# A change to a kernel

A Trainium2 kernel in Tile. Each change is traced through the code before it is run; then its result is given, and at the end why.

## The inputs

From the reference program:

~~~python
D_MODEL = 1024
BATCH = 1
SEQ = 2048
DEPTH = 1
HEAD_DIM = 64
MIX_WIDTH = D_MODEL
FOX_HEADS = (MIX_WIDTH // 2) // HEAD_DIM
SWA_Q_HEADS = (MIX_WIDTH // 2) // HEAD_DIM
SWA_KV_HEADS = 2
SWA_GROUP = SWA_Q_HEADS // SWA_KV_HEADS
WINDOW = 128
Q_BLOCK = 128
ROPE_THETA = 10000.0
RMS_EPS = 1e-6
FOX_W = FOX_HEADS * HEAD_DIM
SWA_W = SWA_Q_HEADS * HEAD_DIM
SWA_KV_W = SWA_KV_HEADS * HEAD_DIM
IN_SIZES = (FOX_W, FOX_W, FOX_W, FOX_HEADS, FOX_W, SWA_W, SWA_KV_W, SWA_KV_W, SWA_W)
IN_WIDTH = FOX_W * 4 + FOX_HEADS + SWA_W * 2 + SWA_KV_W * 2
kernel_name = "hybrid_fox_swa_sink_parallel_heads"
_drawn_inputs = setup_inputs
def setup_inputs(seed: int = 0) -> dict:
    key = jax.random.key(seed)
    ks = jax.random.split(key, 12)
    x = jax.random.normal(ks[0], (BATCH, SEQ, D_MODEL), jnp.float32)
    c = jax.random.normal(ks[1], (BATCH, D_MODEL), jnp.float32)
    positions = jnp.broadcast_to(jnp.arange(SEQ, dtype=jnp.int32)[None, :], (BATCH, SEQ))
    w_ada = jax.random.normal(ks[2], (DEPTH, D_MODEL, 3 * D_MODEL), jnp.float32) * (0.5 * D_MODEL ** -0.5)
    b_ada = jax.random.normal(ks[3], (DEPTH, 3 * D_MODEL), jnp.float32) * 0.02
    g_pre = 1.0 + 0.1 * jax.random.normal(ks[4], (DEPTH, D_MODEL), jnp.float32)
    w_in = jax.random.normal(ks[5], (DEPTH, D_MODEL, IN_WIDTH), jnp.float32) * D_MODEL ** -0.5
    b_fgate = jax.random.uniform(ks[6], (DEPTH, FOX_HEADS), jnp.float32, 1.0, 4.0)
    sinks = jax.random.normal(ks[7], (DEPTH, SWA_Q_HEADS), jnp.float32)
    w_out = jax.random.normal(ks[8], (DEPTH, MIX_WIDTH, D_MODEL), jnp.float32) * MIX_WIDTH ** -0.5
    g_post = 1.0 + 0.1 * jax.random.normal(ks[9], (DEPTH, D_MODEL), jnp.float32)
    return {"x": x, "c": c, "positions": positions, "w_ada": w_ada, "b_ada": b_ada,
            "g_pre": g_pre, "w_in": w_in, "b_fgate": b_fgate, "sinks": sinks,
            "w_out": w_out, "g_post": g_post}
def setup_inputs(seed=0):
    import zlib
    import numpy as np
    out = dict(_drawn_inputs(seed))
    spreads = {}
    factors = {'sinks': 8.0}
    for name, (base, spread) in spreads.items():
        noise = np.random.default_rng([zlib.crc32(name.encode()), seed]).standard_normal(out[name].shape)
        drawn = base * np.exp(spread * noise) if base else spread * noise
        out[name] = __import__('jax').numpy.asarray(drawn.astype(out[name].dtype))
    for name, factor in factors.items():
        out[name] = (out[name] * factor).astype(out[name].dtype)
    return out
~~~

## The kernel

This version passes the check below. Parts that the changes do not touch are left out, as marked.

~~~python
import math
from contextlib import ExitStack
import concourse.bass as bass
import concourse.tile as tile
from concourse import mybir
from concourse.bass_isa import ReduceOp
from concourse.masks import make_identity
from concourse._compat import with_exitstack
F32 = mybir.dt.float32
F16 = mybir.dt.float16
BF16 = mybir.dt.bfloat16
I32 = mybir.dt.int32
# ... lines 13 to 15 left out
P = 128
S = 2048
D = 1024
KT = D // P
NB = S // P
CH = 512
NCH = S // CH
# ... lines 23 to 26 left out
VB = P + 8
# ... lines 28 to 35 left out
def hybrid_layer(
    ctx: ExitStack,
# ... lines 38 to 51 left out
):
    nc = tc.nc
    V, A, G, PE, SP = nc.vector, nc.scalar, nc.gpsimd, nc.tensor, nc.sync
    xs, os_ = x[0], out[0]
    w_ada0, w_in0, w_out0 = w_ada[0], w_in[0], w_out[0]
    DRAM = bass.MemoryType.DRAM
    PSUM = bass.MemoryType.PSUM
    dram = ctx.enter_context(tc.tile_pool(name="dram", bufs=1, space=DRAM))
    bkx = ExitStack()
    ps_bk = bkx.enter_context(tc.tile_pool(name="ps_bk", bufs=1, space=PSUM, reuse_waits="tile"))
    psx = ExitStack()
    ps_x = psx.enter_context(tc.tile_pool(name="ps_x", bufs=5, space=PSUM, reuse_waits="tile"))
    const = ctx.enter_context(tc.tile_pool(name="const", bufs=1))
    small = ctx.enter_context(tc.tile_pool(name="small", bufs=4))
    o_d = [dram.tile([CH, D], F32, name=f"o_d{t}") for t in range(NCH)]
    z_d = dram.tile([KT, P, S], F32, name="z_d")
# ... lines 68 to 74 left out
    def rsqrt_mean(dst, ss, n):
        v = sm(n, "rs_v")
        V.tensor_scalar(v[:], ss, 1.0 / D, EPS, op0=ALU.mult, op1=ALU.add)
        y = sm(n, "rs_y")
        h = small.tile([P, n], I32, tag="rs_h", name="rs_h")
        V.tensor_scalar(h[:], v[:].bitcast(I32), 1, None, op0=ALU.logical_shift_right)
        V.tensor_scalar(y[:].bitcast(I32), h[:], -1, 0x5F3759DF, op0=ALU.mult, op1=ALU.add)
        V.tensor_scalar(v[:], v[:], -0.5, None, op0=ALU.mult)
        for it in range(3):
            t = sm(n, "rs_t")
            if n == 1:
                V.scalar_tensor_tensor(t[:], y[:], y[:], v[:], op0=ALU.mult, op1=ALU.mult)
            else:
                V.tensor_tensor(t[:], y[:], y[:], op=ALU.mult)
                V.tensor_tensor(t[:], t[:], v[:], op=ALU.mult)
            y2 = dst if it == 2 else sm(n, "rs_y")
            V.scalar_tensor_tensor(y2[:], t[:], 1.5, y[:], op0=ALU.add, op1=ALU.mult)
            y = y2
    def root_scale(dst, ss):
        h = small.tile([P, 1], I32, tag="rs_h", name="sc_h")
# ... lines 95 to 100 stand in the diff
    wpq = right.enter_context(tc.tile_pool(name="wpq", bufs=1, side="right"))
    mxp = right.enter_context(tc.tile_pool(name="mxp", bufs=3, side="right"))
    early = ExitStack()
    def early_pool(name, bufs):
        return early.enter_context(tc.tile_pool(name=name, bufs=bufs, side="right", reuse_waits="tile"))
    xin, hst, vbw = early_pool("xin", 4), early_pool("hst", 3), early_pool("vbw", 1)
# ... lines 107 to 113 stand in the diff
    wmx = const.tile([P, 32], F32, name="wmx")
    wmt = [const.tile([P, 32], F32, name=f"wmt{n}") for n in range(2)]
    V.memset(wmx[:], 0.0)
    Gp = const.tile([P, KT], F32, name="Gp")
    Shp = const.tile([P, KT], F32, name="Shp")
    ident = const.tile([P, P], F32, name="ident")
    identh = const.tile([P, P], F16, name="identh")
    lift = const.tile([P, 1], F32, name="lift")
    pfl = const.tile([P, 1], F32, name="pfl")
    csum = const.tile([P, 8, NB], F32, name="csum")
    dmask = const.tile([P, P], BF16, name="dmask")
    triu = const.tile([P, P], F32, name="triu")
    ones = const.tile([P, P], F32, name="ones")
    sil = const.tile([P, KT], F32, name="sil")
    kf = const.tile([P, 1], F32, name="kf")
    mxs = const.tile([P, 4], F32, name="mxs")
# ... lines 130 to 134 left out
    wsc = const.tile([P, KT], F32, name="wsc")
# ... lines 136 to 141 left out
    held, order_ = set(), [0, 1, 2]
# ... lines 143 to 155 left out
    def after(n, f):
        late.append([n, f])
# ... lines 158 to 165 left out
    def w_load(key, pieces, eng=None):
        width = VB if key == "vb" else P
        raw = (vbw if key == "vb" else wpool).tile([P, KT, width], F32, tag="wraw", name=f"wr_{key}")
        o = 0
        for col0, n in pieces:
            (eng or G).dma_start(raw[:, :, o:o + n], w_in0[:, col0:col0 + n].rearrange("(k p) n -> p k n", p=P))
            o += n
        wq[key] = [raw]
    def w_max(key):
# ... lines 175 to 178 left out
        def put():
            G.dma_start(md[:].rearrange("(b j) o -> b (j o)", b=4),
                    mt[:].rearrange("(b r) j -> b r j", b=4)[:, 0, :])
            wq[key].append(md)
        if lag[0]:
            after(lag[0], put)
        else:
            put()
    def w_back(key):
        mxr = mxp.tile([P, P], F32, tag="mxr", name="mxr")
        G.dma_start(mxr[:], wq[key].pop().rearrange("p o -> (p o)").partition_broadcast(P))
        wq[key].append(mxr)
    def w_scale(key):
        floor = key[:2] == "qk"
        raw, mxr = wq[key]
        if key in first:
# ... lines 195 to 205 left out
        wq[key] = [raw, pw, sw]
    def w_high(key):
        raw, pw, sw = wq[key]
        width = VB if key == "vb" else P
        pool = vbw if key == "vb" else wpq if key[0] in "qk" else wpool
        whl = pool.tile([P, 2, KT, width], F16, tag="whl", name=f"wh_{key}")
        A.activation(whl[:, 0], raw[:], AF.Identity, scale=sw[:])
        wq[key].append(whl)
    def w_low(key, part, parts=2):
        raw, pw, sw, whl = wq[key]
        ks = slice(KT * part // parts, KT * (part + 1) // parts)
        V.scalar_tensor_tensor(whl[:, 1, ks], raw[:, ks], sw[:], whl[:, 0, ks], op0=ALU.mult, op1=ALU.subtract)
        if part == parts - 1:
# ... lines 219 to 225 left out
    scl, isc, czs, kaps = {}, {}, {}, {}
    def col(name):
        return const.tile([P, 1], F32, name=name)
    def w_done(key):
        kind, j = key[:2], key[2:]
        pw = pws[key]
        if kind == "qk":
# ... lines 233 to 243 left out
        else:
            czs[key] = col(f"cz_{key}")
            V.tensor_scalar(czs[key][:], pw[:], pH[:], 2.0 ** -29, op0=ALU.mult, op1=ALU.mult)
            n = int(j) + (4 if kind == "zb" else 0)
            V.tensor_tensor(fac8[:, n:n + 1], kaps["vb" if kind == "zb" else f"va{j}"][:], czs[key][:], op=ALU.mult)
    def pieces(key):
# ... lines 250 to 252 left out
        if kind == "qk":
            return [(OFF_QA + j * 64, 64), (OFF_KA + j * 64, 64)]
        return [({"qb": OFF_QB, "kb": OFF_KB, "va": OFF_VA, "za": OFF_ZA, "zb": OFF_ZB}[kind] + j * P, P)]
    def proj_units(key, ci, evac):
        st_ = {}
        def unit(k):
            if k == 0:
                st_[0] = bank(True)
            whl, ps = wq[key], bk[st_[0]][:]
            for n, (a, b) in enumerate(((0, 0), (0, 1), (1, 0))):
                PE.matmul(ps, whl[:, a, k, :], hT[ci][:, b, k, :],
                          start=(k == 0 and n == 0), stop=(k == KT - 1 and n == 2))
            if k == KT - 1:
                evac(ps, lambda: release(st_[0]))
        return [lambda k=k: unit(k) for k in range(KT)]
    def value_units(key, ci, dst):
        st_ = {}
        def unit(n_):
            if n_ == 0:
                st_[0] = bank(True)
            whl, ps = wq[key], bk[st_[0]][:]
            u = n_ // 2
            for k in range(4 * (n_ % 2), 4 * (n_ % 2) + 4):
                for n, (a, b) in enumerate(((0, 0), (1, 0), (0, 1))):
                    PE.matmul(ps[:, u * P:(u + 1) * P], hT[ci][:, a, k, u * P:(u + 1) * P], whl[:, b, k, :],
                              start=(k == 0 and n == 0), stop=(k == KT - 1 and n == 2))
            if n_ == 7:
                hi, lo = dst()
                pv4 = ps.rearrange("p (t h d) -> p t h d", t=4, h=2)
                after(1, lambda: A.activation(hi, pv4, AF.Copy, scale=PS_SCALE))
                def low():
                    for h in range(2):
                        V.scalar_tensor_tensor(lo[:, :, h], pv4[:, :, h], PS_SCALE, hi[:, :, h],
                                               op0=ALU.mult, op1=ALU.subtract)
                    release(st_[0])
                after(2, low)
# ... lines 289 to 295 stand in the diff
                if lag[0]:
                    after(lag[0], store)
                else:
                    store()
            def store():
                G.dma_start(z_d[kt, :, ci * CH:(ci + 1) * CH], t[:])
# ... lines 302 to 308 stand in the diff
        else:
            xt[t] = (xlate["pool"] if t >= 12 else xin).tile([P, D], F32, tag="xt", name=f"xt{t}")[:]
        SP.dma_start(xt[t], xs[t * P:(t + 1) * P, :])
    def squares(ci, us=range(4)):
        if ci not in rstd:
            rstd[ci] = sm(4, "ss"), sm(4, "rst")
        for u in us:
            junk = hst.tile([P, D], BF16, tag="junk", name="junk", bufs=1)
            A.activation(junk[:], xt[ci * 4 + u], AF.Square, accum_out=rstd[ci][0][:, u:u + 1])
    def root(ci):
        ss, rst = rstd[ci]
        rsqrt_mean(rst, ss[:], 4)
    def normal(ci, us=range(4)):
        for u in us:
            t, r = ci * 4 + u, rstd[ci][1][:, u:u + 1]
            if ci == 0 or (ci == 1 and u % 2):
                A.activation(xt[t], xt[t], AF.Copy, scale=r)
            else:
                V.tensor_scalar(xt[t], xt[t], r, None, op0=ALU.mult)
    def turn(ci, k):
        px = ps_x.tile([P, CH], F32, tag="x", name="px")
        for u in range(4):
            PE.transpose(px[:, u * P:(u + 1) * P], xt[ci * 4 + u][:, k * P:(k + 1) * P], ident[:])
        hf = hst.tile([P, CH], F32, tag="hf", name="hf")
        hi, lo = hT[ci][:, 0, k, :], hT[ci][:, 1, k, :]
        high = k % 2 == 0 if ci else k in (0, 4)
        def scaled():
            for dst in ([hi] if high else []) + [hf[:]]:
                A.activation(dst, px[:], AF.Identity, scale=Gp[:, k:k + 1], bias=Shp[:, k:k + 1])
        def split():
            if not high:
                V.tensor_copy(hi, hf[:])
            V.tensor_tensor(lo, hf[:], hi, op=ALU.subtract)
        return scaled, split
    def turn_x(ci, k):
        scaled, split = turn(ci, k)
        after(1, scaled)
        after(2, split)
    def spread(g):
        gr, gc = slice(32 * g, 32 * g + 32), slice(g * CH, (g + 1) * CH)
        for r in range(4):
            rr = slice(32 * r, 32 * r + 32)
            SP.dma_start(cosT[rr, gc], cs_[gr, :])
            SP.dma_start(sinT[rr, gc], (sp_ if r % 2 else sn_)[gr, :])
    start = ExitStack()
    st = start.enter_context(tc.tile_pool(name="start", bufs=1, reuse_waits="tile"))
    wad = start.enter_context(tc.tile_pool(name="wad", bufs=8, reuse_waits="tile"))
    with tc.manual_schedule():
        rows = st.tile([P, P], F32, name="rows")
        posi = st.tile([P, CH], I32, name="posi")
        ifr = st.tile([P, 1], F32, name="ifr")
        A.dma_start(ifr[:], inv_freq)
        for g in range(4):
            A.dma_start(posi[32 * g:32 * g + 32, :], positions[0, g * CH:(g + 1) * CH].partition_broadcast(32))
# ... lines 363 to 365 left out
        SP.dma_start(rows[0:8], c[0].rearrange("(k p) -> k p", p=P))
        SP.dma_start(rows[8:16], g_pre[0].rearrange("(k p) -> k p", p=P))
        SP.dma_start(rows[16:40], b_ada[0].rearrange("(k p) -> k p", p=P))
        wa = {}
        def load_ada(half, k):
            wa[half, k] = wad.tile([P, D], F32, tag="wa", name=f"wa{half}{k}")
            SP.dma_start(wa[half, k][:], w_ada0[k * P:(k + 1) * P, half * D:(half + 1) * D])
# ... lines 373 to 375 left out
        for key in first[:2]:
            w_load(key, pieces(key))
        G.dma_start(snk[:], sinks[0].partition_broadcast(P))
        G.dma_start(bfg[:], b_fgate[0].partition_broadcast(P))
        V.tensor_copy(identh[:], ident[:])
        PE.transpose(bk[0][:, :P], rows[:], ident[:])
        cols = st.tile([P, 40], F32, name="cols")
        V.tensor_copy(cols[:], bk[0][:, :40])
        th = st.tile([P, KT], F32, name="th")
        A.activation(th[:], cols[:, 0:8], AF.Tanh, scale=0.5)
        hc = st.tile([P, KT], F32, name="hc")
        V.tensor_scalar(hc[:], cols[:, 0:8], 0.5, None, op0=ALU.mult)
        V.scalar_tensor_tensor(sil[:], th[:], 1.0, hc[:], op0=ALU.add, op1=ALU.mult)
        silb = st.tile([P, KT, 32], F32, name="silb")
        V.tensor_copy(silb[:], sil[:].unsqueeze(2).broadcast_to([P, KT, 32]))
        sel = st.tile([P, P], F32, name="sel")
# ... lines 392 to 395 left out
        arow = [st.tile([P, D], F32, name=f"arow{n}") for n in range(2)]
# ... lines 397 to 402 left out
        def ada_row(half, n):
            A.activation(arow[half][:, n * CH:(n + 1) * CH], pm[half][n][:], AF.Copy)
# ... lines 405 to 412 left out
        zero = st.tile([P, 2 * P], F32, name="zero")
        V.memset(zero[:], 0.0)
        bm1 = st.tile([P, 2 * P], F32, name="bm1")
        G.affine_select(bm1[:], zero[:], [[-1, 2 * P]], ALU.is_ge, NEG, base=P, channel_multiplier=1)
        G.affine_select(bmask[:], bm1[:], [[1, 2 * P]], ALU.is_ge, NEG, base=-1, channel_multiplier=-1)
        dm32 = st.tile([P, P], F32, name="dm32")
        G.affine_select(dm32[:], zero[:, :P], [[-1, P]], ALU.is_ge, NEG, base=0, channel_multiplier=1)
        G.affine_select(triu[:], ones[:], [[1, P]], ALU.is_ge, 0.0, base=0, channel_multiplier=-1)
        ang = st.tile([P, CH], F32, name="ang")
        kh = st.tile([P, CH], F32, name="kh")
        kl = st.tile([P, CH], F32, name="kl")
# ... lines 424 to 430 left out
        V.tensor_tensor(kl[:], kl[:], kh[:], op=ALU.subtract)
        rest, parts = TWO_PI, []
        for _ in range(3):
            e = math.floor(math.log2(rest))
            q = 2.0 ** (e - 11)
            part = math.floor(rest / q) * q
            parts.append(part)
            rest -= part
        for part in parts:
            for kk in (kh, kl):
                V.scalar_tensor_tensor(ang[:], kk[:], -part, ang[:], op0=ALU.mult, op1=ALU.add)
# ... lines 442 to 446 left out
        A.activation(sp_[:], ang[:], AF.Sin)
        V.scalar_tensor_tensor(kh[:], ang[:], -1.0, ang[:], op0=ALU.mult, op1=ALU.max)
        V.tensor_scalar(kh[:], kh[:], -1.0, math.pi / 2, op0=ALU.mult, op1=ALU.add)
        A.activation(cs_[:], kh[:], AF.Sin)
        A.activation(sn_[:], sp_[:], AF.Copy, scale=-1.0)
        A.activation(dmask[:], dm32[:], AF.Copy)
        def col8(name):
            return st.tile([P, KT], F32, name=name)
# ... lines 455 to 458 left out
        w_load("zb0", pieces("zb0"), SP)
        for t in range(4, 8):
            load_x(t)
        w_load("zb1", pieces("zb1"), SP)
        for k in range(0, KT, 2):
            ada_two(1, k)
        mx3 = st.tile([P, 3], F32, name="mx3")
        for n, key in enumerate(first[:2]):
            V.tensor_reduce(mx3[:, n:n + 1], wq[key][0][:], axis=AX.XY, op=ALU.max, apply_absolute_value=True)
        def over_all(cols_, dst, name):
            n = cols_.shape[1]
            PE.transpose(bk[0][0:n, 0:P], cols_, ident[:])
            m = st.tile([n, 1], F32, name=f"m{name}")
            V.tensor_reduce(m[:], bk[0][0:n, 0:P], axis=AX.X, op=ALU.max)
            d = st.tile([n, n], F32, name=f"d{name}")
# ... lines 474 to 477 left out
        for n, key in enumerate(first[:2]):
# ... lines 479 to 494 left out
        pre = st.tile([P, 1], F32, name="pre")
# ... lines 496 to 505 left out
        rm = st.tile([P, 2], F32, name="rm")
# ... lines 507 to 509 left out
        rmx = st.tile([P, 1], F32, name="rmx")
# ... lines 511 to 518 left out
        bm = st.tile([P, 1], F32, name="bm")
# ... lines 520 to 522 left out
        ipH = st.tile([P, 1], F32, name="ipH")
# ... lines 524 to 542 left out
        for key in ("kb", "vb"):
# ... lines 544 to 547 left out
    def open_fox():
# ... lines 549 to 552 left out
        fxv = right.enter_context(tc.tile_pool(name="fxv", bufs=1, side="right", reuse_waits="tile"))
        vt = fx["vt"] = fxv.tile([P, NB, 8, VW], F16, name="vt")
        fx["lk"] = fxv.tile([P, 3, NB], F16, name="lk")
        fx["lq"] = [fxv.tile([P, 2, 4], F16, name=f"lq{n}") for n in range(2)]
        fx["cst"] = cst = fxv.tile([P, 2, XR], F16, name="cst")
# ... lines 558 to 565 left out
    def swa_pool(name, bufs, **kw):
        return swa.enter_context(tc.tile_pool(name=name, bufs=bufs, reuse_waits="tile", **kw))
    op_ = swa_pool("op", 3)
    onp = swa_pool("onp", 2)
    stp = swa_pool("stp", 2)
# ... lines 571 to 574 left out
    xlate["pool"] = xlx.enter_context(tc.tile_pool(name="xlate", bufs=4, reuse_waits="tile"))
    fl = fap.tile([P, NB, 8], F32, name="fl")
    kst = [kvp.tile([P, 2, S], F16, name=f"kst{g}") for g in range(2)]
    vb = kvp.tile([P, NB, 2, P], F16, name="vb")
    turn_lag = [0]
    def evac_rope(ci, finish, pool):
        cols_ = slice(ci * CH, (ci + 1) * CH)
        def evac(ps, free):
            qf = swt.tile([P, CH], F32, tag="qf", name="qf")
            qs = swt.tile([P, CH], F32, tag="qs", name="qs")
            qc = op_.tile([P, CH], F32, tag="tz", name="qc")
            stg = (pool or abp).tile([P, 2, CH], F16, tag="st", name="stb")
            def copy():
                A.activation(qf[:], ps, AF.Copy, scale=PS_SCALE)
                for r in range(4):
                    SP.dma_start(qs[32 * r:32 * r + 32, :], qf[32 * (r ^ 1):32 * (r ^ 1) + 32, :])
            def cos():
                V.scalar_tensor_tensor(qc[:], ps, PS_SCALE, cosT[:, cols_], op0=ALU.mult, op1=ALU.mult)
                free()
            def low():
                V.tensor_tensor(stg[:, 1, :], qc[:], stg[:, 0, :], op=ALU.subtract)
                finish(stg)
            after(1, copy)
            after(2, cos)
            d = turn_lag[0]
            after(5 + d, lambda: G.tensor_tensor(qs[:], qs[:], sinT[:, cols_], op=ALU.mult))
            after(6 + d, lambda: V.tensor_tensor(qc[:], qc[:], qs[:], op=ALU.add))
            after(7 + d, lambda: A.activation(stg[:, 0, :], qc[:], AF.Copy))
            after(8 + d, low)
        return evac
    def kb_units(ci):
        cols_ = slice(ci * CH, (ci + 1) * CH)
        def finish(stg):
            for g in range(2):
                for h in range(2):
                    SP.dma_start(kst[g][64 * h:64 * h + 64, :, cols_], stg[64 * g:64 * g + 64, :, :])
        return proj_units("kb", ci, evac_rope(ci, finish, stp))
    def vb_units(ci):
        st_ = {}
        def unit(n_):
# ... lines 615 to 618 left out
            ps = bk[st_[u // 2]][:, o:o + VB]
            for k in range(4 * (n_ % 2), 4 * (n_ % 2) + 4):
                for n, (a, b) in enumerate(((0, 0), (1, 0), (0, 1))):
                    PE.matmul(ps, hT[ci][:, a, k, u * P:(u + 1) * P], whl[:, b, k, :],
                              start=(k == 0 and n == 0), stop=(k == KT - 1 and n == 2))
            if n_ % 4 == 3:
                t0, n = 4 * ci + 2 * (u // 2), st_[u // 2]
                ps2 = bk[n][:, 0:2 * VB].rearrange("p (t c) -> p t c", t=2)
                def high():
                    for h in range(2):
                        A.activation(vb[:, t0:t0 + 2, h, 0:64], ps2[:, :, 64 * h:64 * h + 64], AF.Copy, scale=PS_SCALE)
                def low():
                    for h in range(2):
                        V.scalar_tensor_tensor(vb[:, t0:t0 + 2, h, 64:128], ps2[:, :, 64 * h:64 * h + 64], PS_SCALE,
                                               vb[:, t0:t0 + 2, h, 0:64], op0=ALU.mult, op1=ALU.subtract)
# ... lines 634 to 636 left out
                after(1, high)
                after(2, low)
        return [lambda n=n: unit(n) for n in range(8)]
    def gates():
# ... lines 641 to 644 left out
        def logs():
            A.activation(na, na, AF.Exp)
            A.activation(na, na, AF.Ln, bias=1.0)
# ... lines 648 to 670 left out
        after(1, logs)
        after(3, total)
        after(4, sums)
# ... lines 674 to 678 left out
    class Pair:
# ... lines 680 to 694 left out
        def maxima(self):
            key = f"qb{self.j}"
            snk2 = snk[:, 2 * self.j:2 * self.j + 2]
            self.sm_ = sws.tile([P, 2, 2, 2 * P + 1], F32, tag="ss", name="sm_")
            m = sm(4, "b_m")
            self.nb = sm(4, "b_nb")
            for e, (i, k0, nk) in enumerate(self.blocks):
                w = nk * P
                G.tensor_copy(self.sm_[:, e, :, w:w + 1], snk2.unsqueeze(2))
                for h in range(2):
                    V.tensor_tensor_reduce(self.sm_[:, e, h, :w], self.pss[:, h, e * 2 * P:e * 2 * P + w],
                                           bmask[:, 2 * P - w:], scale=scl[key][:], scalar=snk2[:, h:h + 1],
                                           op0=ALU.add, op1=ALU.max, accum_out=m[:, 2 * e + h:2 * e + h + 1])
                V.tensor_scalar(self.nb[:, 2 * e:2 * e + 2], m[:, 2 * e:2 * e + 2], -1.0, LIFT,
                                op0=ALU.mult, op1=ALU.add)
        def exps(self):
            self.rs = sm(4, "b_rs")
            for e, (i, k0, nk) in enumerate(self.blocks):
                for h in range(2):
                    p, c = self.sm_[:, e, h, :nk * P + 1], slice(2 * e + h, 2 * e + h + 1)
                    A.activation(p, p, AF.Exp, bias=self.nb[:, c], accum_out=self.rs[:, c])
        def split(self):
            n = self.nt * P
            m = 8 * self.j + self.i // 2
            part = [ring[(2 * m + a) % 3] for a in range(2)]
            self.ptt = ptp.tile([P, 2, 8, P], F16, tag="pt", name="ptb")
# ... lines 721 to 724 left out
            cuts = [(p, [t[:, at * P:at * P + k * p.shape[2]].rearrange("p (k c) -> p k c", k=k) for t in part])
                    for p, at, k in cuts]
            def high():
                for p, (hi, lo) in cuts:
                    A.activation(hi, p, AF.Copy)
                SP.dma_start_transpose(self.ptt[:, 0, 0:self.nt, :], part[0][:, 0:n])
            def low():
                for p, (hi, lo) in cuts:
                    V.tensor_tensor(lo, p, hi, op=ALU.subtract)
                SP.dma_start_transpose(self.ptt[:, 1, 0:self.nt, :], part[1][:, 0:n])
                self.rinv = sm(4, "b_ri")
                V.reciprocal(self.rinv[:], self.rs[:])
            after(1, high)
            after(2, low)
        def pv(self):
# ... lines 740 to 748 left out
            def out_():
                on = onp.tile([P, 2, P], F32, tag="on", name="on")
                V.tensor_tensor(on[:].rearrange("p e (h d) -> p (e h) d", h=2), po[:],
                                self.rinv[:].unsqueeze(2).broadcast_to([P, 4, 64]), op=ALU.mult)
                G.dma_start(o_d[i // 4][(i % 4) * P:(i % 4 + 2) * P, (4 + j) * P:(5 + j) * P]
                            .rearrange("(e p) c -> p e c", p=P), on[:])
            after(1, out_)
    pkeys, punits = [], []
    def add(key, us):
        if key not in pkeys and key not in ("kb", "vb"):
            at = len(punits) - (24 if key[:2] == "za" else 0)
            leads = (46, 36, 26, 15, 11, 8, 7, 5) if key[:2] in ("va", "zb") else (46, 36, 26, 14, 9, 6, 4, 3)
            fs = (lambda: w_load(key, pieces(key)), lambda: w_max(key), lambda: w_back(key), lambda: w_scale(key),
                  lambda: w_high(key), lambda: w_low(key, 0), lambda: w_low(key, 1), lambda: w_done(key))
            for n, f in enumerate(fs):
                if key == "zb0":
                    if n >= 3:
                        events.setdefault(n + 9, []).append(f)
                elif key == "zb1":
                    if n >= 3:
                        events.setdefault((18, 20, 22, 24, 25)[n - 3], []).append(f)
                else:
                    events.setdefault(max(at - leads[n], n), []).append(f)
        if key not in pkeys:
            pkeys.append(key)
        punits.extend(us)
    events = {}
    others = []
    for kind, j in (("zb", 0), ("zb", 1), ("va", 0), ("zb", 2), ("zb", 3), ("va", 1), ("va", 2)):
        key = f"{kind}{j}"
        others += [(key, va_units(j, ci) if kind == "va" else proj_units(key, ci, evac_z(4 + j, key, ci)))
                   for ci in range(NCH)]
# ... lines 781 to 797 left out
    for ci in range(NCH):
        n0 = len(punits)
        add("kb", kb_units(ci))
        add("vb", vb_units(ci))
        if ci < 3:
            add(*others[ci])
            add(*others[NCH + ci])
            mine, punits[n0:] = punits[n0:], []
            at_ = [14, 16, 18, 20, 22, 24, 26, 28] if ci else [17, 19, 21, 23, 25, 27, 29, 31]
            for n, u in enumerate(mine):
                punits.append(u)
                if n in at_:
                    punits.append(lambda ci=ci, k=at_.index(n): turn_x(ci + 1, k))
# ... lines 811 to 818 left out
    n0 = len(punits)
# ... lines 820 to 822 left out
    add(*others[NCH - 1])
    add("qb0", qb_units(0, 1))
    add(*others[2 * NCH - 1])
    N_PRO = len(punits)
    qbs = [(f"qb{c_ // 4}", qb_units(c_ // 4, c_ % 4)) for c_ in range(2, 16)]
    n_o = 2 * NCH
    for n, (key, us) in enumerate(qbs):
        add(key, us)
        lim = 2 * NCH + n + 1 if n + 1 < len(qbs) else len(others)
# ... lines 832 to 834 left out
    N_SWA = len(punits)
    for ci in range(2):
        add("va3", va_units(3, ci))
    def evac_qk(hd, ci):
        cols_ = slice(ci * CH, (ci + 1) * CH)
        def evac(ps, free):
            T = Ts[hd % 2]
            stg = stp.tile([P, 2, CH], F16, tag="st", name="stq")
            def lo():
                V.scalar_tensor_tensor(stg[:, 1, :], ps, PS_SCALE, stg[:, 0, :], op0=ALU.mult, op1=ALU.subtract)
                free()
                for n in range(2):
                    SP.dma_start(T[0:64, n, cols_], stg[0:64, 0, :])
                SP.dma_start(T[64:128, 3, cols_], stg[64:128, 0, :])
                SP.dma_start(T[0:64, 2:4, cols_], stg[64:128, :, :])
                SP.dma_start(T[64:128, 1, cols_], stg[0:64, 1, :])
            after(1, lambda: A.activation(stg[:, 0, :], ps, AF.Copy, scale=PS_SCALE))
            after(2, lo)
        return evac
    def qk_units(hd, ci):
        return proj_units(f"qk{hd}", ci, evac_qk(hd, ci))
    def za_units(hd, n):
        j, ci = hd // 2, 2 * (hd % 2) + n
        return proj_units(f"za{j}", ci, evac_z(j, f"za{j}", ci))
    for ci in range(NCH):
        add("qk0", qk_units(0, ci))
    N_QK0 = len(punits)
    for ci in range(2, NCH):
        add("va3", va_units(3, ci))
# ... lines 864 to 873 stand in the diff
        for _ in range(n):
            for f in events.pop(pos[0], []):
                f()
            punits[pos[0]]()
            pos[0] += 1
            if each:
                each()
    cnt = [0]
    def tick2():
        cnt[0] += 1
        if cnt[0] % 2 == 0:
            tick()
    swa_order = tc.manual_schedule()
    with swa_order:
        fill(N_PRO - 2, tick2)
        psx.close()
# ... lines 890 to 894 left out
        ring = [(stp if n < 2 else spp).tile([P, 2, CH], F16, tag="st", name=f"sp{n}")[:]
# ... lines 896 to 904 left out
        for n, wd in enumerate(windows):
            goal = base + (N_SWA - base) * (n + 1) // NW
            todo = goal - pos[0]
            part = [todo * (m + 1) // 4 - todo * m // 4 for m in range(4)]
# ... lines 909 to 911 left out
            fill(part[0])
            tick()
            fill(part[1])
# ... lines 915 to 920 left out
            fill(part[2])
            tick()
            fill(part[3])
# ... lines 924 to 938 left out
    def fox_pool(name, bufs, **kw):
        return fox.enter_context(tc.tile_pool(name=name, bufs=bufs, reuse_waits="tile", **kw))
# ... lines 941 to 945 left out
    foxl, foxo = ExitStack(), ExitStack()
    op_ = foxl.enter_context(tc.tile_pool(name="opa", bufs=2, reuse_waits="tile"))
    stp = foxl.enter_context(tc.tile_pool(name="stpa", bufs=3, reuse_waits="tile"))
    fxq = fox_pool("fxq", 1, side="right")
    gat = fox_pool("gat", 1, side="right")
# ... lines 951 to 954 left out
    def w_square(m):
        if m:
            t = wsq.pop(m - 1)[:]
            A.activation(t, t, AF.Square, accum_out=wss[:, m - 1:m])
        if m < 32:
            wsq[m] = wsp.tile([P, 2 * P], F32, tag="wsq", name="wsq")
            SP.dma_start(wsq[m][:], w_out0[m // 4 * P:(m // 4 + 1) * P, m % 4 * 2 * P:(m % 4 + 1) * 2 * P])
# ... lines 962 to 967 left out
    cmask = gat.tile([P, CH], BF16, name="cmask")
    fxs = ExitStack()
    fxp = fxs.enter_context(tc.tile_pool(name="fxp", bufs=3, side="right", reuse_waits="tile"))
    fxh = fxs.enter_context(tc.tile_pool(name="fxh", bufs=3, side="right", reuse_waits="tile"))
    gacc = gat.tile([P, D], F32, name="gacc")
    gw = {}
    def gate_load(k):
        gw[k] = gat.tile([P, D], F32, tag="gw", name=f"gw{k}")
        src = {KT: b_ada[0, 2 * D:3 * D].partition_broadcast(P), KT + 1: g_post[0].partition_broadcast(P)}
        G.dma_start(gw[k][:], src[k] if k in src else w_ada0[k * P:(k + 1) * P, 2 * D:3 * D])
    def gate_use(k):
        if k == 0:
            V.tensor_scalar(gacc[:], gw[k][:], sil[:, 0:1], None, op0=ALU.mult)
        elif k < KT:
            V.scalar_tensor_tensor(gacc[:], gw[k][:], sil[:, k:k + 1], gacc[:], op0=ALU.mult, op1=ALU.add)
        elif k == KT:
            for n in range(2):
                cc = slice(n * CH, (n + 1) * CH)
                pg = bk[bank()][:]
                PE.matmul(pg, ones[:], gacc[:, cc], start=True, stop=True)
                V.tensor_tensor(gw[k][:, cc], pg, gw[k][:, cc], op=ALU.add)
            V.tensor_copy(gacc[:], gw[k][:])
        else:
            V.tensor_tensor(gacc[:], gacc[:], gw[k][:], op=ALU.mult)
    def const_rows(n, slot):
        px = bk[bank()][:]
        PE.matmul(px[0:XR, 0:P], fx["cst"][:, slot // 2, :], identh[:], start=True, stop=True)
        for c_ in range(NCH):
            after(1, lambda c_=c_: A.activation(
                Ts[n][64:XR, slot, c_ * CH:(c_ + 1) * CH].rearrange("p (u q) -> p u q", u=4),
                px[64:XR, 0:P].unsqueeze(1).broadcast_to([XR - 64, 4, P]), AF.Copy))
    def ext_rows(cols, w, places):
        px = bk[bank()][:]
        PE.matmul(px[0:w, 0:P], cols, identh[:], start=True, stop=True)
        rw = fxr.tile([48, P], F16, tag="rw", name="rw")
        def put():
            A.activation(rw[0:w, :], px[0:w, 0:P], AF.Copy)
            for c0, n, dst in places:
                SP.dma_start(dst, rw[c0:c0 + n, :])
        after(1, put)
    vt, lk, lq = fx["vt"], fx["lk"], fx["lq"]
    Ts = [fxq.tile([P, 4, S], F16, name=f"T{n}") for n in range(2)]
    def key_limbs(hd):
        cv = sm(NB, "a_cv")
        V.tensor_scalar(cv[:], csum[:, hd, :], isc[f"qk{hd}"][:], None, op0=ALU.mult)
# ... lines 1013 to 1023 left out
    def max_units(hd, ci):
        T = Ts[hd % 2]
        def seg(u, pc):
# ... lines 1027 to 1036 left out
            else:
                V.tensor_tensor_reduce(mx[:, :w], mx[:, :w], cmask[:, CH - w:], scale=1.0, scalar=2 * NEG,
                                       op0=ALU.add, op1=ALU.max, accum_out=m3[:, u, pc:pc + 1])
# ... lines 1040 to 1058 left out
    class Step:
# ... lines 1060 to 1067 left out
        def scores(self):
            T, ci = Ts[self.hd % 2], self.ci
            self.st = ps_st.tile([P, 2 * CH], F32, tag="st", name="sta")
            for b, u0, o in self.blocks:
# ... lines 1072 to 1075 left out
                PE.matmul(self.st[:, o:o + w], T[:, 3, kb_], T[:, 1, qc], start=True, stop=False)
                PE.matmul(self.st[:, o:o + w], T[0:XR, 2, kb_], T[0:XR, 0, qc], start=False, stop=True)
        def exp32(self):
            self.p32 = fxp.tile([P, 2 * CH], F32, tag="p32", name="p32")
            A.activation(self.p32[:, :self.w], self.st[:, :self.w], AF.Exp, scale=scl[f"qk{self.hd}"][:], bias=lift[:])
            if self.blocks[0][0] >= 4 * self.ci:
                n = self.blocks[1][2]
                pd = self.p32[:, :2 * n].rearrange("p (b q) -> p b q", b=2)[:, :, :P]
                G.affine_select(pd, pd, [[0, 2], [1, P]], ALU.is_ge, 0.0, base=0, channel_multiplier=-1)
        def high(self):
            self.ph = fxh.tile([P, 2, 2 * CH], F16, tag="ph", name="pha")
            A.activation(self.ph[:, 0, :self.w], self.p32[:, :self.w], AF.Copy)
        def low(self):
            V.tensor_tensor(self.ph[:, 1, :self.w], self.p32[:, :self.w], self.ph[:, 0, :self.w], op=ALU.subtract)
        def pv(self):
# ... lines 1091 to 1102 left out
            if self.last:
                rinv = sm(4, "a_ri")
                V.reciprocal(rinv[:], po[:, :, 64])
                on = op_.tile([P, 4, 64], F32, tag="ona", name="ona")
                V.tensor_tensor(on[:], po[:, :, 0:64], rinv[:].unsqueeze(2).broadcast_to([P, 4, 64]), op=ALU.mult)
                SP.dma_start(o_d[self.ci][:, hd * 64:(hd + 1) * 64].rearrange("(u p) d -> p u d", p=P), on[:])
        po_ = {}
    steps = []
    for hd in range(8):
        for ci in range(NCH):
            bl = [[b, b + 1] for b in range(0, 4 * ci + 4, 2)]
            steps += [Step(hd, ci, b, n == 0, n == len(bl) - 1) for n, b in enumerate(bl)]
    NS = len(steps) // 8
    munits, ext = [], None
    for hd in range(8):
        for ci in range(NCH):
            us, ext2 = max_units(hd, ci)
# ... lines 1120 to 1126 stand in the diff
        nonlocal op_, stp
        foxl.close()
# ... lines 1129 to 1138 stand in the diff
        V.reciprocal(fm[:], fm[:])
        V.tensor_tensor(ysc[:], wrt[:], fm[:], op=ALU.mult)
        V.tensor_scalar(wsc[:], fac8[:], ysc[:], None, op0=ALU.mult)
    w_raw = {}
    def w_out_load(m):
        k, cc = m % KT, slice((m // KT) * CH, (m // KT + 1) * CH)
        w_raw[m] = stp.tile([P, CH], F32, tag="st", name=f"wo{m}")
        SP.dma_start(w_raw[m][:], w_out0[k * P:(k + 1) * P, cc])
    def w_out_split(m):
        k, cc = m % KT, slice((m // KT) * CH, (m // KT + 1) * CH)
# ... lines 1149 to 1155 stand in the diff
        def load(self):
            t = self.t
            rows_ = slice(t * P, (t + 1) * P)
            self.o = Ts[0][:, t % 2, :].bitcast(F32)
            SP.dma_start(self.o, o_d[t // 4][(t % 4) * P:(t % 4 + 1) * P, :])
            self.z = Ts[0][:, 2 + t % 2, :].bitcast(F32).rearrange("p (k n) -> p k n", k=KT)
            SP.dma_start(self.z, z_d[:, :, rows_].rearrange("k p n -> p k n"))
        def turn(self, lag):
            px = [bk[bank()][:].rearrange("p (k n) -> p k n", k=4) for _ in range(2)]
            for k in range(KT):
                PE.transpose(px[k // 4][:, k % 4, :], self.o[:, k * P:(k + 1) * P], ident[:])
            self.hl = wpool.tile([P, 2, KT, P], F16, tag=("whl", "wraw")[self.t % 2], name="oz")
            self.sc = sm(1, "w_pw")
            hi, lo = self.hl[:, 0], self.hl[:, 1]
            gs = sm(1, "w_mx")
            def gate():
                for h in range(2):
                    z = self.z[:, 4 * h:4 * h + 4, :]
                    V.tensor_tensor(z, px[h], z, op=ALU.mult)
            def squares_():
                junk = stp.tile([P, KT, P], BF16, tag="st", name="zj")
                A.activation(junk[:], self.z, AF.Square, accum_out=gs[:])
            def scale_():
                pg = bk[bank()][:, 0:1]
                PE.matmul(pg, ones[:], gs[:], start=True, stop=True)
                root_scale(self.sc[:], pg)
            after(1, gate)
            after(2, squares_)
            after(lag, scale_)
            after(lag + 1, lambda: A.activation(hi, self.z, AF.Copy, scale=self.sc[:]))
            after(lag + 2, lambda: V.scalar_tensor_tensor(lo, self.z, self.sc[:], hi, op0=ALU.mult, op1=ALU.subtract))
        def product(self, n, k):
            cc = slice(n * CH, (n + 1) * CH)
            if k == 0:
                self.b = bank(True)
                if n == 0:
                    self.ss = sm(2, "y_ss")
                else:
                    self.x = oio["x"]()
                    SP.dma_start(self.x[:], xs[self.t * P:(self.t + 1) * P, :])
            py, b = bk[self.b][:], self.b
            for m_, (i, j) in enumerate(((0, 0), (0, 1), (1, 0))):
                PE.matmul(py, self.hl[:, i, k, :], w_slot(8 * j + k)[:, cc],
                          start=(k == 0 and m_ == 0), stop=(k == KT - 1 and m_ == 2))
            if k < KT - 1:
                return
            def evac():
                if n == 0:
                    self.y = oio["y"]()
                junk = stp.tile([P, 2, CH], BF16, tag="st", name="yj")
                A.activation(junk[:, 0, :], py, AF.Square, accum_out=self.ss[:, n:n + 1])
                V.tensor_tensor(self.y[:, cc], py, gacc[:, cc], op=ALU.mult)
                release(b)
            after(1, evac)
            if n == 1:
                last = self.t == NB - 1
                after(2 if last else 4, self.root)
                after(2 if last else 7, self.store)
        def root(self):
            ss = self.ss
            inv = sm(1, "w_sw")
            V.tensor_tensor(inv[:], self.sc[:], ysc[:], op=ALU.mult)
            V.reciprocal(inv[:], inv[:])
            V.tensor_tensor(ss[:, 0:1], ss[:, 0:1], ss[:, 1:2], op=ALU.add)
            V.tensor_scalar(ss[:, 0:1], ss[:, 0:1], inv[:], inv[:], op0=ALU.mult, op1=ALU.mult)
            rst = sm(1, "y_rs")
            rsqrt_mean(rst, ss[:, 0:1], 1)
            V.tensor_tensor(rst[:], rst[:], inv[:], op=ALU.mult)
            self.rst = rst
        def store(self):
            y, rst = self.y, self.rst
            parts = 2 if self.t == NB - 1 else 1
            for n in range(parts):
                cc = slice(n * D // parts, (n + 1) * D // parts)
                V.scalar_tensor_tensor(y[:, cc], y[:, cc], rst[:], self.x[:, cc], op0=ALU.mult, op1=ALU.add)
                SP.dma_start(os_[self.t * P:(self.t + 1) * P, cc], y[:, cc])
# ... lines 1232 to 1246 left out
                outs[oloads[opos[0]]].load()
            ounits[opos[0]]()
            opos[0] += 1
            if each:
                each()
    with tc.manual_schedule():
        mi = 0
        V.memset(cmask[:], 0.0)
        V.tensor_copy(cmask[:, 3 * P:], dmask[:])
        for n in range(2):
            for slot in (2, 0):
                const_rows(n, slot)
                tick()
        fill(8, tick2)
        key_limbs(0)
# ... lines 1262 to 1268 stand in the diff
                mi += 1
            tick2()
# ... lines 1271 to 1277 stand in the diff
        w_acc = 0
        lag[0] = 4
# ... lines 1280 to 1287 stand in the diff
            todo = []
            nmn = m_goal - mi
            a = b = 0
            while a < npn or b < nmn:
                if b >= nmn or (a < npn and a * nmn <= b * npn):
                    todo.append(lambda: fil(1))
                    a += 1
                else:
                    todo.append(munits[mi + b])
# ... lines 1297 to 1303 stand in the diff
                    w_out_load(m)
            stp_.exp32()
            tick()
            if s:
                steps[s - 1].low()
            if hd == 7:
                for m in w_at.get(r, []):
                    w_out_split(m)
            for u in todo[:half]:
                u()
            stp_.high()
            if s + 1 < len(steps):
                steps[s + 1].scores()
            tick()
            if s >= PV_LAG:
# ... lines 1319 to 1325 stand in the diff
            if hd == 7 and r == 0:
                for m in w_at[2] + w_at[3]:
                    w_out_load(m)
            if hd == 7 and r in (4, 6):
                outs[r // 2 - 2].load()
            if hd == 7 and r in (6, 8):
                outs[r // 2 - 3].turn(4)
            if s % 4 == 1 and s // 4 <= 32:
                w_square(s // 4)
            if s == 136:
                w_root()
            if s % 8 == 2 and s // 8 < KT + 2:
                gate_load(s // 8)
            if s % 8 == 7 and s // 8 < KT + 2:
                gate_use(s // 8)
        assert pos[0] == len(punits) and mi == len(munits) and opos[0] == N_IN and not events
        tick()
        steps[-1].low()
        for n in range(PV_LAG, 0, -1):
# ... lines 1345 to 1351 left out
    foxo.close()
# ... lines 1353 to 1356 left out
_OUTS = [((1, S, D), "float32")]
# ... lines 1358 to 1379 left out
~~~

## The check

Each version is built for the chip and then run in the instruction-level simulator with its race detector on. The run must end, and the outputs must be finite and agree with the reference within bounds. A version can fail by a data race, a semaphore race, a deadlock, NaN or inf, wrong values, a read of memory that it has not written, or a refusal by the build. The simulator fills memory that was never written with NaN and refuses most reads of bytes that still belong to an earlier tile. Tile gives a tile its slot at its first write; tiles of one tag take their slots in the order in which the code first writes them, while other ready work may be reordered; a deadlock over slots is found when the kernel is built.

## Change 1, to the kernel above

~~~diff
--- before.py
+++ after.py
@@ -95,6 +95,7 @@
         V.tensor_scalar(h[:], ss.bitcast(I32), 1, None, op0=ALU.logical_shift_right)
         V.tensor_scalar(dst.bitcast(I32), h[:], -1, 0x5F3759DF + (15 << 23), op0=ALU.mult, op1=ALU.add)
     right = ExitStack()
+    hpb = ctx.enter_context(tc.tile_pool(name="hpb", bufs=1))
     hpx = ExitStack()
     hpool = hpx.enter_context(tc.tile_pool(name="hpool", bufs=1))
     wpool = right.enter_context(tc.tile_pool(name="wpool", bufs=2, side="right"))
@@ -107,7 +108,7 @@
     trig = early_pool("trig", 1)
     swx = ExitStack()
     swc = swx.enter_context(tc.tile_pool(name="swc", bufs=1))
-    hT = [hpool.tile([P, 2, KT, CH], F16, name=f"hT{i}") for i in range(NCH)]
+    hT = [(hpool if i < 2 else hpb).tile([P, 2, KT, CH], F16, name=f"hT{i}") for i in range(NCH)]
     cosT = swc.tile([P, S], F32, name="cosT")
     sinT = swc.tile([P, S], F32, name="sinT")
     pH = const.tile([P, 1], F32, name="pH")
@@ -289,7 +290,7 @@
         return [lambda n=n: unit(n) for n in range(8)]
     def evac_z(kt, key, ci):
         def evac(ps, free):
-            t = op_.tile([P, CH], F32, tag="tz", name="tz")
+            t = (stp if "w" in oio else op_).tile([P, CH], F32, tag=("st" if "w" in oio else "tz"), name="tz")
             def mul():
                 V.scalar_tensor_tensor(t[:], t[:], 1.0, ps, op0=ALU.add, op1=ALU.mult)
                 free()
@@ -302,7 +303,7 @@
             after(1, lambda: A.activation(t[:], ps, AF.Tanh, scale=czs[key][:]))
             after(2, mul)
         return evac
-    xt, rstd, xlate = {}, {}, {}
+    xt, rstd, xlate, oio = {}, {}, {}, {}
     def load_x(t):
         if t // 4 == 1:
             xt[t] = hT[3][:, (t % 4) // 2, 4 * (t % 2):4 * (t % 2) + 4, :].rearrange("p k n -> p (k n)").bitcast(F32)
@@ -864,10 +865,10 @@
     N_V3 = len(punits)
     for hd in range(1, 9):
         for part in range(6):
-            if part in (3, 5):
-                add(f"za{(hd - 1) // 2}", za_units(hd - 1, (part - 3) // 2))
+            if part > 3:
+                add(f"za{(hd - 1) // 2}", za_units(hd - 1, part - 4))
             elif hd < 8:
-                add(f"qk{hd}", qk_units(hd, (0, 1, 2, 0, 3)[part]))
+                add(f"qk{hd}", qk_units(hd, part))
     windows = [Pair(j, i) for j in range(4) for i in range(0, NB, 2)]
     pos = [0]
     def fill(n, each=None):
@@ -1120,7 +1121,7 @@
             munits += us[:2] + ([ext] if ext else []) + us[2:]
             ext = ext2
     munits += [lambda: None, lambda: None, ext]
-    M_HEAD, M_LEAD, PV_LAG = 44, 26, 2
+    M_HEAD, M_LEAD, PV_LAG, P_LEAD, P_LAST = 44, 36, 2, 16, 16
     def w_slot(n):
         return oio["w"][:, n // KT, n % KT, :]
     def open_out():
@@ -1129,10 +1130,17 @@
         hpx.close()
         wo = foxo.enter_context(tc.tile_pool(name="wo", bufs=1, reuse_waits="tile"))
         op_ = foxo.enter_context(tc.tile_pool(name="opo", bufs=2, reuse_waits="tile"))
-        stp = foxo.enter_context(tc.tile_pool(name="stpo", bufs=6, reuse_waits="tile"))
-        oxy = foxo.enter_context(tc.tile_pool(name="oxy", bufs=2, reuse_waits="tile"))
-        oio["x"] = lambda: oxy.tile([P, D], F32, tag="xr", name="xr")
-        oio["y"] = lambda: oxy.tile([P, D], F32, tag="yg", name="yg")
+        stp = foxo.enter_context(tc.tile_pool(name="stpo", bufs=5, reuse_waits="tile"))
+        oxy = [hT[2][:, a, 4 * b:4 * b + 4, :].rearrange("p k n -> p (k n)").bitcast(F32)
+               for a in range(2) for b in range(2)]
+        def rotate(key, views):
+            n = [0]
+            def next_():
+                n[0] += 1
+                return views[n[0] % 2]
+            oio[key] = next_
+        rotate("x", oxy[:2])
+        rotate("y", oxy[2:])
         oio["w"] = wo.tile([P, 2, KT, D], F16, name="wohl")
         fm = sm(1, "w_p2")
         V.tensor_reduce(fm[:], fac8[:], axis=AX.X, op=ALU.max)
@@ -1149,7 +1157,6 @@
         raw, hi = w_raw.pop(m), w_slot(k)[:, cc]
         A.activation(hi, raw[:], AF.Copy, scale=wsc[:, k:k + 1])
         V.scalar_tensor_tensor(w_slot(8 + k)[:, cc], raw[:], wsc[:, k:k + 1], hi, op0=ALU.mult, op1=ALU.subtract)
-    oio = {}
     class Out:
         def __init__(self, t):
             self.t = t
@@ -1262,7 +1269,7 @@
         key_rows(0)
         tick()
         while pos[0] < N_V3 or mi < M_LEAD:
-            if pos[0] < N_V3:
+            if pos[0] < N_V3 + P_LEAD:
                 fill(1)
             if mi < M_LEAD and pos[0] >= N_QK0 - 10:
                 munits[mi]()
@@ -1271,7 +1278,7 @@
         for _ in range(3):
             tick()
         steps[0].scores()
-        p0, p_tot = pos[0], len(punits) - pos[0]
+        p0, p_tot = N_V3, len(punits) - N_V3
         w_at = {2: [0], 3: [1], 4: [2], 5: [3], 6: [4], 8: [5], 10: [6], 11: [7], 12: [8], 13: [9], 14: [10],
                 15: [11, 12], 16: [13, 14], 17: [15]}
         w_all = sum(s.w for s in steps[:7 * NS])
@@ -1280,8 +1287,10 @@
         for s, stp_ in enumerate(steps):
             hd, r = divmod(s, NS)
             w_acc += stp_.w
-            npn = p0 + min(p_tot, 14 + p_tot * w_acc // w_all) - pos[0]
+            npn = p0 + P_LEAD + (p_tot - P_LEAD - P_LAST) * w_acc // w_all - pos[0]
             fil = fill
+            if hd == 7 and r < 8:
+                npn = len(punits) - P_LAST + P_LAST * (r + 1) // 8 - pos[0]
             if hd == 7 and r >= 8:
                 npn, fil = N_IN * max(r - 9, 0) // (NS - 10) - opos[0], ofill
             m_goal = min(len(munits), M_LEAD + int(round((s + 1) * M_HEAD / NS)))
@@ -1297,7 +1306,7 @@
                     b += 1
             mi = m_goal
             half = (len(todo) + 1) // 2
-            if r == 2 and hd + 1 < 8:
+            if r == 1 and hd + 1 < 8:
                 key_limbs(hd + 1)
             if hd == 7 and r:
                 for m in w_at.get(r + 3, []):
@@ -1319,7 +1328,7 @@
                 steps[s - PV_LAG].pv()
             for u in todo[half:]:
                 u()
-            if r == 3 and hd + 1 < 8:
+            if r == 2 and hd + 1 < 8:
                 key_rows(hd + 1)
             if hd == 7 and r == 0:
                 open_out()
~~~

### Trace

1. The diff, in order.
 - A new left pool `hpb` (bufs=1) sits below `hpool`; hT[2] and hT[3] move into it.
 - `evac_z` takes its tile from `stp`, tag "st", once "w" is in `oio`; otherwise from `op_`, tag "tz".
 - `oio` is created earlier, and the later `oio = {}` is dropped.
 - Units per head become four qk groups, then two za groups.
 - M_LEAD goes from 26 to 36; P_LEAD and P_LAST are 16.
 - In `open_out`, `stpo` goes from 6 to 5 buffers, and pool `oxy` becomes four fp32 views of hT[2].
 - The lead-in loop, `p0`, `p_tot` and `npn` change.
 - `key_limbs` moves to r=1 and `key_rows` to r=2.

2. Are hT[0] and hT[1] dead when `hpx.close()` runs? Each head hd=1..7 adds 32 qk and 16 za units, and hd=8 adds 16 za, so p_tot = 7*48+16 = 352. At the end of head index 6, w_acc = w_all and the goal is p0+16+320 = len-16. The last 16 units are `za_units(7, 0/1)` with ci = 2*(7%2)+n = 2, 3. These read only hT[2] and hT[3], in `hpb`, which stays open. Closed.

3. Are the hT[2] views free when `oxy` first writes them? za7 ci=2 is units len-16..len-9. The goal `len(punits) - P_LAST + P_LAST * (r + 1) // 8` is len-8 at r=3, so the ci=2 reads end there. The first x or y write comes from `product`, driven by `ofill`, which starts at r=10. A view has 4*512 fp16 = 1024 fp32, matching [P, D]. The views lie on one tile, so the tile's access history orders later reuse. Closed.

4. `"w" in oio` is tested when the evacuation is called, at the eighth unit of a group. For za7 these calls come at r=3 and r=7, after `open_out` at r=0, so `stp` is then `stpo`. [P, CH] fp32 is 2 KiB, the same as "wo", "zj" and "yj". `oio` exists before the first evacuation, so no name is missing.

5. Space in `open_out`, per partition. Freed: hT[0] and hT[1] at 16 KiB each = 32 KiB, plus `foxl` (opa: tz 2*2, ona 2*1; stpa 3*2) = 12 KiB. Taken: wohl 2*8*1024*2 = 32 KiB, stpo 5*2 = 10 KiB, opo ona 2*1 = 2 KiB. The two sums agree at 44 KiB. Space closes.

6. Weight tables for the new unit order. The first za group of a key now lies 32 units after its qk group. Its `at` is 24 lower, so `w_high` falls at a-24-9 = a-33, one unit before the qk group. `wpool` has two "whl" slots and the previous za key holds one. For qk, `wpq` has one slot and `w_high` runs 9 units ahead, inside the 16 za units, when the previous qk weights are no longer read. Closed.

7. Do the maximum units of the next head run before its q and k exist? Segments per head are 4+8+12+16 = 40 plus inserted exts, so head 7 starts at munit 7*40+27 = 307. In head 6, m_goal is 36+round(123*2.2) = 307 after r=2, and 309 after r=3. So 307 runs at r=3. qk7 ci=0 ends at unit p0+295, run in r=2 (goal p0+16+280 = p0+296, taking step widths as 1024, 896, 384). That unit falls in the second half of `todo`, after both ticks. Its `lo`, with the DMAs into `T`, then runs on r=3's second tick, while munit 307 is in r=3's first half. If the segment reads `T` when called (its body is left out), it sees head 5's rows. What is computed is a stabilising maximum for 128 queries. The softmax ratio cancels an offset, so only range or precision suffers, if the stale maximum is far off. A possible value fault, not a certain one.

8. `key_limbs` at r=1 and `key_rows` at r=2 still precede munit 307 at r=3. The rows they replace served a head whose scores are all issued. Closed.

9. Slots of `stpo`: how many "st" tiles are alive at once? A raw tile lives from `w_out_load(m)` to `w_out_split(m)`. Loads at step r are `w_at.get(r + 3)`, and splits at r come after the first tick.
 - r=0 loads 0, 1. r=1 loads 2. r=2 loads 3 (four held), then splits 0. r=3 holds four, then three.
 - r=8 loads 7 (5, 6, 7 held), then splits 5. r=10 loads 9: 6..9, four held.
 - r=12 loads 11 and 12: 8..12, five held; split 8 leaves four.
 - r=13 loads 13 and 14: 9..14, six held; split 9 leaves five.
 - r=14 loads 15: 10..15, six; split 10 leaves 11..15, five.
 - r=15 splits 11 and 12, leaving three.
 The peak is six. Six slots held it exactly; five do not.

10. What about the tz tiles in the same tag? The first is written around r=3 or 4 beside three or four raw tiles, and the second around r=8, stored about six ticks later. At r=9 there are three raw, tz and zj, five; at r=10 four raw and tz, five. That stretch fits.

11. Does the sixth tile only stall, or close a cycle? wo14's first write is the SP DMA at r=13. Its slot comes from wo9, whose last reader is the `V.scalar_tensor_tensor` of `w_out_split(9)`, traced later under `manual_schedule`. If slots are granted strictly in traced order, that alone is a cycle. If only each engine keeps its order, SP stalls and split 9 can run.

12. In the second case the next "st" writer matters. From split 9 at r=13 to the splits at r=15, no slot is free. `product` writes `yj` by `A.activation(junk[:, 0, :], ...)` one tick after a k=7 unit. Were that to fall here, the ACT write would wait for a slot that needs the ACT copy and Vector subtract of a split traced behind it. Under `tc.manual_schedule()` ScalarE keeps the traced order, so it cannot be overtaken. N_IN is left out. If it were 16, the goal 16*(r-9)//10 is 8 at r=14, so the first `yj` would come at r=14 or the first tick of r=15, with 11..15 holding all five slots. With six slots there was one free.

13. Weighing. Lifetimes of hT, space, names and the weight tables close. The stale maximum of step 7 is a softer risk. The firmest fact is six live tiles in a five-slot tag at r=13 and r=14. The forecast is a slot cycle found when the kernel is built. The doubt is whether the manual order lets the splits pass the waiting write, and where `yj` falls.

Verdict before the run: it deadlocks (chance of passing: 36 in 100).

### Result

The version deadlocked.

~~~text
DeadlockException: Deadlock detected!
Tile yj_14695 (needed by I-14696, InstActivation from kernel.py::1213) is waiting for a slot of tag 'st' of pool 'stpo' (bufs=5); all of that tag's slots are held by wo11_14551, wo12_14553, wo13_14603, wo14_14605, wo15_14645.
If the tiles on a line above must be live at the same time, raise bufs= for their tag or give some of them another tag.
  line 1385, in kernel: with _tile.TileContext(nc) as tc:
~~~

## Trying a fix

Steps 9 and 12 of the trace already found this fault. In tag `st` of `stpo` (bufs=5), wo11 to wo15 hold every slot when the `yj` activation comes, and ACT cannot pass it to reach their splits. `bufs=5` set it off. Step 5's space total leaves no sixth slot, so a repair must load the pieces later.

~~~diff
--- before.py
+++ after.py
@@ -1309,7 +1309,4 @@
             if r == 1 and hd + 1 < 8:
                 key_limbs(hd + 1)
-            if hd == 7 and r:
-                for m in w_at.get(r + 3, []):
-                    w_out_load(m)
             stp_.exp32()
             tick()
@@ -1319,4 +1316,7 @@
                 for m in w_at.get(r, []):
                     w_out_split(m)
+                if r:
+                    for m in w_at.get(r + 2, []):
+                        w_out_load(m)
             for u in todo[:half]:
                 u()
@@ -1334,5 +1334,5 @@
                 open_out()
             if hd == 7 and r == 0:
-                for m in w_at[2] + w_at[3]:
+                for m in w_at[2]:
                     w_out_load(m)
             if hd == 7 and r in (4, 6):
~~~

Loading two steps ahead and after the splits holds at most four raw tiles, 11 to 14 at r=14; r=15 holds 13 to 15. One slot stays for `yj` or `zj`, each used only by its own ACT instruction. The z tiles meet at most three raw ones. Every piece is still loaded once, before its split, and space is unchanged. The main risk is hidden: head 7's maxima may read `T` before its q and k arrive, as step 7 feared. Chance of passing: 66 in 100.

The patched version passed the check.

The run confirms that later loads leave `yj` a slot; it was a simulator run, not one on a chip. The patch cures the fault for the check, keeping `bufs=5`. It gives up about one step of load lead. No hunk was tested alone. "leaves no sixth slot" is unproven: step 5 balances freed against taken space, and other free space is not shown. So "must load the pieces later" is too strong: a sixth buffer, another tag for `yj` or earlier splits were not tried. The feared stale maximum rests on a left-out body; its order is unchanged.

## Why change 1 failed

The rule is the checker's: a tile needs a free slot at its first write, and under `tc.manual_schedule()` a write waiting on ScalarE is not passed by a later activation on that engine. Before the change `stpo` had six buffers, one more than the five raw tiles held there, so the junk tile found a slot.

On a chip. The build stops while the instructions are being ordered, so no program exists and nothing reaches a chip.

The trace in hindsight. The forecast was right. Step 12 decided it, with "11..15 holding all five slots". Its N_IN of 16 was a guess on a left-out line, yet the message bears out the holders.

Step 9's "The peak is six" counts tiles before that step's split. The build got past wo14 and wo15, so step 11's strict-order cycle at wo14 did not stop it: the loads could wait for splits 9 and 10. Step 9's "five do not" is thus wrong as a reason for these loads to fail. Step 13's "six live tiles in a five-slot tag" is therefore not the cause; the five raw tiles plus `yj` are.

Step 7's stale-maximum doubt rests on left-out lines. The patched version leaves that order unchanged and passed, so it caused no failure there.

To carry over. When a shared tag loses a buffer or gains a writer, list the tiles held at each step by load and split. Where they fill every slot, check whether another writer of that tag is traced ahead of any instruction that the next release needs, on that instruction's engine.
